# A change to a kernel

A Trainium2 kernel in raw Bass for eight cores. Each change is traced through the code before it is run; then its result is given, and at the end why.

## The inputs

From the reference program:

~~~python
D_MODEL = 1024
BATCH = 16
SEQ = 2048
DEPTH = 2
CHUNK = 64
N_A_LAYERS = DEPTH // 2
N_B_LAYERS = DEPTH - N_A_LAYERS
GMLP_BLOCK = 128
GMLP_WIDTH = D_MODEL
GMLP_GROUPS = 8
GMLP_GROUP_DIM = GMLP_WIDTH // GMLP_GROUPS
N_HEADS = 16
HEAD_DIM = D_MODEL // N_HEADS
LEFT_CHUNKS = 8
BAND = (LEFT_CHUNKS + 1) * CHUNK
PAD = LEFT_CHUNKS * CHUNK
REL_CLIP = 128
REL_SIZE = 2 * REL_CLIP + 1
D_FF = ((8 * D_MODEL // 3 + 127) // 128) * 128
CONV_WIDTH = 3
EPS = 1e-6
NEG_INF = -1e30
def setup_inputs(seed: int = 0) -> dict:
    key = jax.random.key(seed)
    ks = jax.random.split(key, 20)
    nrm = lambda k, shape, s: jax.random.normal(k, shape, jnp.float32) * s
    gain = lambda k, shape: 1.0 + nrm(k, shape, 0.02)
    HD = N_HEADS * HEAD_DIM
    return {
        "x": nrm(ks[0], (BATCH, SEQ, D_MODEL), 1.0),
        "a_norm_g": gain(ks[1], (N_A_LAYERS, D_MODEL)),
        "a_w_in": nrm(ks[2], (N_A_LAYERS, D_MODEL, 2 * GMLP_WIDTH), D_MODEL ** -0.5),
        "a_v_norm_g": gain(ks[3], (N_A_LAYERS, GMLP_WIDTH)),
        "a_w_s": nrm(ks[4], (N_A_LAYERS, GMLP_GROUPS, GMLP_BLOCK, GMLP_BLOCK), GMLP_BLOCK ** -0.5),
        "a_b_s": 1.0 + nrm(ks[5], (N_A_LAYERS, GMLP_GROUPS, GMLP_BLOCK), 0.01),
        "a_w_out": nrm(ks[6], (N_A_LAYERS, GMLP_WIDTH, D_MODEL), GMLP_WIDTH ** -0.5),
        "kv_norm_g": gain(ks[7], (D_MODEL,)),
        "w_kv": nrm(ks[8], (D_MODEL, 2 * HD), D_MODEL ** -0.5),
        "b_norm_g": gain(ks[9], (N_B_LAYERS, D_MODEL)),
        "b_w_q": nrm(ks[10], (N_B_LAYERS, D_MODEL, HD), D_MODEL ** -0.5),
        "b_rel_bias": nrm(ks[11], (N_B_LAYERS, N_HEADS, REL_SIZE), 0.5),
        "b_w_o": nrm(ks[12], (N_B_LAYERS, HD, D_MODEL), HD ** -0.5),
        "f_norm_g": gain(ks[13], (DEPTH, D_MODEL)),
        "f_w_in": nrm(ks[14], (DEPTH, D_MODEL, 2 * D_FF), D_MODEL ** -0.5),
        "f_conv_w": nrm(ks[15], (DEPTH, CONV_WIDTH, 2 * D_FF), CONV_WIDTH ** -0.5),
        "f_conv_b": nrm(ks[16], (DEPTH, 2 * D_FF), 0.01),
        "f_w_down": nrm(ks[17], (DEPTH, D_FF, D_MODEL), D_FF ** -0.5),
        "final_norm_g": gain(ks[18], (D_MODEL,)),
    }
~~~

## The kernel

This version passes the check below. Parts that the changes do not touch are left out, as marked.

~~~python
import numpy as np
from contextlib import ExitStack
import concourse.bass as bass
import concourse.mybir as mybir
from concourse.bass_utils import run_bass_kernel_spmd
F32 = mybir.dt.float32
BF16 = mybir.dt.bfloat16
AF = mybir.ActivationFunctionType
ALU = mybir.AluOpType
D = 1024
NTOK = 4096
SEQ = 2048
DFF = 2816
EPS = 1e-6
SB_BYTES = 212000
# ... lines 16 to 25 stand in the diff
        self.es = es
        self.big = es.enter_context(nc.sbuf_tensor("big", [128, SB_BYTES // 2], BF16))
        self.ps = es.enter_context(nc.psum_tensor("ps", [128, 4096], F32))
        self.psb = self.ps.bitcast(BF16)
        self.off = ZONE_C
# ... lines 31 to 36 stand in the diff
        self.g_q = self.const([8], F32)
        self.cb = self.const([16], F32)
        self.ncb = self.const([16], F32)
        self.row_gain = self.const([1024], F32)
        self.junk = self.const([1024], BF16)
        self.identf = self.at(ZONE_W + 21 * 4096, [128], F32)
        self.s_ident = self.sem("ident_step")
        self.s_ga = self.sem("a_gain_in")
        self.s_par = self.sem("params_in")
        self.s_scaled = self.sem("params_scaled")
    def sem(self, name):
        return self.es.enter_context(self.nc.semaphore(name))
    def sems(self, name, n):
        return [self.sem("%s%d" % (name, i)) for i in range(n)]
    def const(self, shape, dtype):
        start = self.off
        self.off += (int(np.prod(shape)) * (4 if dtype == F32 else 2) + 31) // 32 * 32
        assert self.off <= SB_BYTES, "SBUF overflow: %d" % self.off
        return self.at(start, shape, dtype)
    def at(self, start, shape, dtype):
        nbytes = int(np.prod(shape)) * (4 if dtype == F32 else 2)
        ap = self.big[:, start // 2: start // 2 + nbytes // 2]
        if dtype == F32:
            ap = ap.bitcast(F32)
        if len(shape) == 2:
            ap = ap.rearrange("p (a b) -> p a b", a=shape[0], b=shape[1])
        elif len(shape) == 3:
            ap = ap.rearrange("p (a b c) -> p a b c", a=shape[0], b=shape[1], c=shape[2])
        return ap
    def bank(self, b, n=512):
        return self.ps[:, b * 512: b * 512 + n]
    def bank_bf(self, b):
        return self.psb[:, b * 1024:(b + 1) * 1024].rearrange("p (k t) -> p k t", k=8, t=128)
    def unit(self, u):
        return self.ps[:, u * 1024:(u + 1) * 1024]
    def pe_transposes(self, e, src, bank):
        ins = None
        for k in range(8):
            ins = e.transpose(out=self.psb[:, bank * 1024 + k * 128: bank * 1024 + (k + 1) * 128],
                              in_=src[:, k * 128:(k + 1) * 128], identity=self.ident)
        return ins
    def dve_gain_copy(self, e, out, bank, gain):
        return e.tensor_tensor(out=out, in0=self.bank_bf(bank), in1=gain.unsqueeze(2).to_broadcast([128, 8, 128]),
                               op=ALU.mult)
    def pool_consts(self, e):
        e.memset(self.identf, 0.0).then_inc(self.s_ident, 1)
        e.wait_ge(self.s_ident, 1)
        e.affine_select(out=self.identf, in_=self.identf, pattern=[[-1, 128]], compare_op=ALU.not_equal,
                        fill=1.0, base=0, channel_multiplier=1).then_inc(self.s_ident, 1)
# ... lines 86 to 93 left out
    def sp_params(self, e, w):
        e.dma_start(out=self.g_a, in_=w["a_gcol"][:, :]).then_inc(self.s_ga, 16)
        for l in range(2):
            e.dma_start(out=self.g_f[l], in_=w["f_gcol%d" % l][:, :]).then_inc(self.s_par, 16)
            e.dma_start(out=self.cw[l].rearrange("p a b -> p (a b)"), in_=w["f_cw%d" % l][:, :]).then_inc(self.s_par, 16)
# ... lines 99 to 101 left out
class Power:
    def __init__(self, core, name):
        self.core = core
        self.st = core.const([4, 4], F32)
# ... lines 106 to 110 left out
    def pool_power(self, e, n):
        st = self.st[:, n % 4, :]
        e.wait_ge(self.summed, n + 1)
        e.tensor_scalar(out=st[:, 1:2], in0=st[:, 0:1], scalar1=1.0 / D, scalar2=EPS, op0=ALU.mult,
                        op1=ALU.add).then_inc(self.meaned, 1)
# ... lines 116 to 120 left out
class Rows:
    def __init__(self, core, h_d):
        self.core, self.h_d = core, h_d
        self.hn = [core.at(ZONE_X + 4096 * i, [1024], F32) for i in range(2)]
        self.hr = [core.at(ZONE_X + 8192 + 4096 * i, [1024], F32) for i in range(2)]
        self.xn = [core.at(ZONE_X + 16384 + 2048 * i, [1024], BF16) for i in range(4)]
        self.hnT_at = ZONE_X + 24576
# ... lines 128 to 133 left out
        self.s_hnT = core.sem("hnT")
# ... lines 135 to 162 left out
    def pe_transpose(self, e, m, bank):
        e.wait_ge(self.s_xn, m + 1)
        self.core.pe_transposes(e, self.xn[m % 4], bank).then_inc(self.s_T, 1)
    def pe_pair(self, e, ring, pair):
        u = ring.pe_wait(e, "T", pair)
        self.pe_transpose(e, 2 * pair, 2 * u)
        self.pe_transpose(e, 2 * pair + 1, 2 * u + 1)
class Ring:
# ... lines 171 to 173 left out
    def use(self, sem, value, *what):
        self.turn[what] = len(self.taken)
        self.taken.append((sem, value))
    def unit(self, *what):
        return self.turn[what] % 4
    def pe_wait(self, e, *what):
        r = self.turn[what]
        if r >= 4:
            e.wait_ge(*self.taken[r - 4])
        return r % 4
class PhaseA:
    NTL = NTOK // 256
    def __init__(self, core, rows, ring, w):
        self.core, self.rows, self.ring, self.w = core, rows, ring, w
        c = core
        self.Wu = c.at(ZONE_D, [8, 1024], BF16)
        self.Wv = c.at(ZONE_D + 16384, [8, 1024], BF16)
        self.Wo_a = c.at(ZONE_D + 32768, [6, 1024], BF16)
        self.v = [c.at(ZONE_G + 4096 * i, [1024], F32) for i in range(2)]
        self.prod = c.at(ZONE_G + 8192, [8, 256], BF16)
        self.wsT = c.at(ZONE_G + 12288, [8, 128], BF16)
        self.bsb = c.at(ZONE_G + 14336, [8, 128], F32)
        self.Wo_b = c.at(ZONE_G + 18432, [2, 1024], BF16)
        self.u = c.at(ZONE_G + 22528, [8, 256], F32)
        self.vn = [c.at(ZONE_G + 30720 + 2048 * i, [1024], BF16) for i in range(2)]
        self.hnT = c.at(rows.hnT_at, [8, 256], BF16)
        self.wsb = c.at(ZONE_W + 21 * 4096 + 2048, [8, 128], BF16)
# ... lines 201 to 211 left out
        self.s_V = c.sem("a_V")
# ... lines 213 to 219 left out
        ring.use(rows.s_hnT, 2, "T", 0)
        self.count_uv(0)
        ring.use(self.s_wsT, 1, "wsT")
        ring.use(rows.s_hnT, 4, "T", 1)
        for t in range(self.NTL):
            ring.use(self.s_prod, 2 * t + 1, "S", t, 0)
            ring.use(self.s_prod, 2 * t + 2, "S", t, 1)
            if t + 1 < self.NTL:
                self.count_uv(t + 1)
            ring.use(rows.s_hnT, 2 * (t + 2) + 2, "T", t + 2)
            ring.use(self.s_h, 2 * t + 1, "O", t, 0)
            ring.use(self.s_h, 2 * t + 2, "O", t, 1)
    def count_uv(self, t):
        self.ring.use(self.s_u, 2 * t + 1, "U", t, 0)
        self.ring.use(self.s_u, 2 * t + 2, "U", t, 1)
        self.ring.use(self.s_v, 2 * t + 1, "V", t, 0)
        self.ring.use(self.s_v, 2 * t + 2, "V", t, 1)
    def ps(self, *what):
        return self.core.unit(self.ring.unit(*what))
# ... lines 239 to 254 left out
    def pe_wsT(self, e):
        u = self.ring.pe_wait(e, "wsT")
        e.wait_ge(self.s_ws, 16)
        for g in range(8):
            ins = e.transpose(out=self.core.psb[:, u * 2048 + g * 128: u * 2048 + (g + 1) * 128],
                              in_=self.wsb[:, g, :], identity=self.core.ident)
        ins.then_inc(self.s_wsT_pe, 1)
    def pe_U(self, e, t):
        e.wait_ge(self.rows.s_hnT, 2 * t + 2)
        for s in range(2):
            u = self.ring.pe_wait(e, "U", t, s)
            if t == 0:
                e.wait_ge(self.s_wu[s], 16)
            for fl in range(4):
                f = 4 * s + fl
                out = self.core.ps[:, u * 1024 + fl * 256: u * 1024 + (fl + 1) * 256]
                for k in range(8):
                    ins = e.matmul(out, lhsT=self.Wu[:, k, f * 128:(f + 1) * 128], rhs=self.hnT[:, k, :],
                                   start=(k == 0), stop=(k == 7))
            ins.then_inc(self.s_U, 1)
    def pe_V(self, e, t):
        if t == 0:
            e.wait_ge(self.s_wv, 32)
        for b in range(2):
            u = self.ring.pe_wait(e, "V", t, b)
            for half in range(2):
                for k in range(8):
                    ins = e.matmul(self.core.bank(2 * u + half), lhsT=self.hnT[:, k, b * 128:(b + 1) * 128],
                                   rhs=self.Wv[:, k, half * 512:(half + 1) * 512], start=(k == 0), stop=(k == 7))
            ins.then_inc(self.s_V, 1)
    def pe_S(self, e, t):
# ... lines 286 to 288 left out
        for s in range(2):
            u = self.ring.pe_wait(e, "S", t, s)
            for gl in range(4):
                g = 4 * s + gl
                for b in range(2):
                    at = u * 1024 + gl * 256 + b * 128
                    ins = e.matmul(self.core.ps[:, at:at + 128], lhsT=self.vn[b][:, g * 128:(g + 1) * 128],
                                   rhs=self.wsT[:, g, :], start=True, stop=True)
            ins.then_inc(self.s_S, 1)
    def pe_O(self, e, t):
# ... lines 299 to 301 left out
        for b in range(2):
            u = self.ring.pe_wait(e, "O", t, b)
            for half in range(2):
                for k in range(8):
                    ins = e.matmul(self.core.bank(2 * u + half), lhsT=self.prod[:, k, b * 128:(b + 1) * 128],
                                   rhs=self.Wo(k)[:, half * 512:(half + 1) * 512], start=(k == 0), stop=(k == 7))
            ins.then_inc(self.s_O, 1)
# ... lines 309 to 322 left out
    def act_u(self, e, t, s):
# ... lines 324 to 326 left out
        e.activation(out=self.u[:, 4 * s:4 * s + 4, :].rearrange("p a b -> p (a b)"), in_=self.ps("U", t, s),
                     func=AF.Gelu_apprx_tanh).then_inc(self.s_u, 1)
    def act_v(self, e, t, b):
        m = 2 * t + b
        e.wait_ge(self.s_V, m + 1)
        if t >= 1:
            e.wait_ge(self.s_vn, m - 1)
        e.activation(out=self.v[b], in_=self.ps("V", t, b), func=AF.Gelu_apprx_tanh).then_inc(self.s_v, 1)
# ... lines 335 to 338 left out
    def dve(self, e, f0):
# ... lines 340 to 342 left out
        self.dve_hnT(e, 0)
        c.dve_scale_params(e)
        e.wait_ge(self.s_wsT_pe, 1)
        e.tensor_copy(out=self.wsT, in_=c.bank_bf(2 * self.ring.unit("wsT"))).then_inc(self.s_wsT, 1)
# ... lines 347 to 349 left out
        self.dve_vn(e, 0, 0)
        self.dve_hnT(e, 1)
        self.dve_vn(e, 0, 1)
        for t in range(self.NTL):
            self.dve_bias(e, t, 0)
            self.dve_bias(e, t, 1)
            self.dve_prod(e, t, 0)
            self.dve_prod(e, t, 1)
            if t + 1 < self.NTL:
                self.dve_vn(e, t + 1, 0)
# ... lines 360 to 369 stand in the diff
            self.dve_residual(e, t, 1)
    def dve_hnT(self, e, t):
        u = self.ring.unit("T", t)
        e.wait_ge(self.s_V, 2 * t)
        for b in range(2):
            e.wait_ge(self.rows.s_T, 2 * t + b + 1)
            self.core.dve_gain_copy(e, self.hnT[:, :, b * 128:(b + 1) * 128], 2 * u + b,
                                    self.core.g_a).then_inc(self.rows.s_hnT, 1)
    def dve_vn(self, e, t, b):
        m = 2 * t + b
# ... lines 380 to 382 left out
    def dve_bias(self, e, t, s):
        ps = self.ps("S", t, s).rearrange("p (g b i) -> p g b i", g=4, b=2, i=128)
        bias = self.bsb[:, 4 * s:4 * s + 4, :].unsqueeze(2).to_broadcast([128, 4, 2, 128])
        e.wait_ge(self.s_S, 2 * t + s + 1)
        e.tensor_tensor(out=ps, in0=ps, in1=bias, op=ALU.add).then_inc(self.s_Sb, 1)
    def dve_prod(self, e, t, s):
# ... lines 389 to 392 left out
        e.tensor_tensor(out=self.prod[:, 4 * s:4 * s + 4, :].rearrange("p a b -> p (a b)"),
                        in0=self.ps("S", t, s), in1=self.u[:, 4 * s:4 * s + 4, :].rearrange("p a b -> p (a b)"),
                        op=ALU.mult).then_inc(self.s_prod, 1)
    def dve_residual(self, e, t, b):
# ... lines 397 to 400 left out
        e.tensor_tensor(out=hr, in0=self.ps("O", t, b), in1=hr, op=ALU.add).then_inc(self.s_h, 1)
    def pool(self, e, f0):
# ... lines 403 to 421 left out
        for t in range(self.NTL):
            if 1 <= t <= 11:
# ... lines 424 to 426 left out
                f0.pool_win(e, 2 * t - 2)
                f0.pool_win(e, 2 * t - 1)
            self.rows.power.pool_power(e, 2 * (t + 2))
            self.rows.power.pool_power(e, 2 * (t + 2) + 1)
            if t + 1 < self.NTL:
                self.vnorm.pool_power(e, 2 * (t + 1))
                self.vnorm.pool_power(e, 2 * (t + 1) + 1)
        e.wait_ge(self.s_U, 2 * self.NTL)
        for q in range(0, 4):
            f0.pool_wd(e, q)
        e.wait_ge(self.s_V, 2 * self.NTL)
# ... lines 438 to 443 stand in the diff
        rows, w = self.rows, self.w
        rows.sp_norm(e, 0)
        rows.sp_norm(e, 1)
        self.core.sp_params(e, w)
        e.dma_start(out=self.gvb, in_=w["a_v_norm_g"].partition_broadcast(128)).then_inc(self.s_row, 16)
        e.dma_start(out=self.bsb.rearrange("p a b -> p (a b)"),
                    in_=w["a_b_s"][0].partition_broadcast(128)).then_inc(self.s_row, 16)
        rows.sp_norm(e, 2)
        rows.sp_norm(e, 3)
        rows.sp_norm(e, 4)
# ... lines 454 to 463 left out
class PhaseF:
    TT = 512
    NTL = NTOK // 512
    SQUARE_AT = {3: 0, 8: 1, 13: 2, 18: 3}
    SCALE_AT = {5: 0, 10: 1, 15: 2, 20: 3}
    WD_PIECES = 11
    def __init__(self, core, rows, w, l):
        self.core, self.rows, self.w, self.l = core, rows, w, l
        self.final = l == 1
        self.base = (32, 96)[l]
        c = core
        n = "f%d_" % l
        TT, NTL = self.TT, self.NTL
        if l == 0:
            at = [ZONE_W + 4096 * q for q in range(22)]
# ... lines 479 to 500 stand in the diff
        self.s_s0 = c.sem(n + "tap0")
        self.s_silu = c.sem(n + "silu")
        self.s_prod = c.sem(n + "prod")
        self.s_D = c.sem(n + "D")
        self.s_res = c.sem(n + "residual")
        self.s_fin = c.sem(n + "final") if self.final else None
        self.s_gfb = c.sem(n + "final_gain_in") if self.final else None
        if l == 0:
            self.win_first = {0: (self.s_win[0], 16 * 22)}
        else:
            self.win_first = {0: (self.s_win[0], 16 * 5), 4: (self.s_win[1], 16 * 4), 8: (self.s_win[2], 16 * 4),
                              12: (self.s_win[3], 16 * 4), 16: (self.s_win[4], 16 * 6)}
    def count(self, ring):
# ... lines 514 to 521 stand in the diff
                    pair = self.pair_ahead(t, b)
                    ring.use(self.rows.s_hnT, 2 * pair + 2, "T", pair)
    def pair_ahead(self, t, b):
        pair = self.base // 2 + 2 * (t + 1) + b
        if b < 2 and t + 1 < self.NTL or b == 0 and not self.final:
            return pair
        return None
    def up_weight(self, j, half, k):
        p = self.piece[2 * (j // 2) + half]
        if p is None:
            return self.split[j % 2][:, k, :]
# ... lines 533 to 542 stand in the diff
                self.pe_up(e, t, j)
            for b in range(4):
                self.pe_down(e, t, b)
                if self.pair_ahead(t, b) is not None:
# ... lines 547 to 563 stand in the diff
        if t == 0 and b == 0:
            e.wait_ge(self.s_wd, 16 * self.WD_PIECES)
        if b == 0:
            e.wait_ge(self.s_prod, 22 * t + 20)
        for k in range(22):
            if b == 0 and k == 20:
                e.wait_ge(self.s_prod, 22 * (t + 1))
            for half in range(2):
                ins = e.matmul(self.core.bank(2 * u + half), lhsT=self.gated[:, k, b * 128:(b + 1) * 128],
                               rhs=self.Wd[:, k, half * 512:(half + 1) * 512], start=(k == 0), stop=(k == 21))
        ins.then_inc(self.s_D, 1)
    def act(self, e, acc_free):
        e.wait_ge(self.core.s_par, 16 * 7)
        e.wait_ge(*acc_free)
        for t in range(self.NTL):
            for j in range(22):
# ... lines 580 to 583 left out
                m = self.base + 4 * (t + 1)
                if j in self.SQUARE_AT and (t + 1 < self.NTL or not self.final):
                    self.rows.act_square(e, m + self.SQUARE_AT[j])
                if j in self.SCALE_AT and (t + 1 < self.NTL or not self.final):
                    self.rows.act_scale(e, m + self.SCALE_AT[j])
            self.act_silu(e, t, 21)
            if self.final:
                for b in range(4):
                    m = 4 * t + b
                    e.wait_ge(self.s_res, m + 1)
                    if m >= 1:
                        e.wait_ge(self.fnorm.summed, m)
                    self.fnorm.act_square(e, m, self.rows.hr[m % 2], self.core.junk)
# ... lines 597 to 612 stand in the diff
            for j in range(22):
                self.dve_taps(e, t, j, 0)
# ... lines 615 to 626 stand in the diff
                    attention.dve_hnT(e, 0, 1, 2 * u + 1, (self.s_up, 44 * self.NTL))
                if self.final and b >= 1:
# ... lines 629 to 661 stand in the diff
        h = self.rows.hr[m % 2]
        e.wait_ge(self.rows.s_hr[m % 2], 16 * (m // 2 + 1))
        e.wait_ge(self.s_D, 4 * t + b + 1)
        e.tensor_tensor(out=h, in0=self.ps("D", t, b), in1=h, op=ALU.add).then_inc(self.s_res, 1)
    def dve_final(self, e, t, b):
        m = 4 * t + b
        h = self.rows.hr[m % 2]
        if m == 0:
            e.wait_ge(self.s_gfb, 16)
        e.wait_ge(self.fnorm.ready, m + 1)
        e.scalar_tensor_tensor(out=h, in0=h, scalar=self.fnorm.value(m), in1=self.gfb, op0=ALU.mult,
                               op1=ALU.mult).then_inc(self.s_fin, 1)
    def pool(self, e, gated_free, attention):
        e.wait_ge(*gated_free)
# ... lines 676 to 683 stand in the diff
                    attention.pool_weight(e, j // 4 - 1, (self.s_up, 44 * t + 2 * j))
            self.pool_prod(e, t, 21)
# ... lines 686 to 691 stand in the diff
        src = self.w["f_w_in%d" % self.l][:, col:col + 256].rearrange("(k p) n -> p k n", p=128)
        group = min((q + 3) // 4 - 1, 4) if self.final and q > 4 else 0
        if self.piece[q] is not None:
            e.dma_start(out=self.piece[q], in_=src).then_inc(self.s_win[group], 16)
        else:
            for part in range(2):
                e.dma_start(out=self.split[part], in_=src[:, :, part * 128:(part + 1) * 128]).then_inc(
                    self.s_win[group], 16)
    def pool_wd(self, e, q):
        e.dma_start(out=self.Wd[:, 2 * q:2 * q + 2, :],
                    in_=self.w["f_w_down%d" % self.l][256 * q:256 * (q + 1), :].rearrange(
                        "(a p) n -> p a n", a=2, p=128)).then_inc(self.s_wd, 16)
    def pool_prod(self, e, t, j):
        n = t * 22 + j
# ... lines 706 to 712 stand in the diff
        for t in range(self.NTL):
            m = self.base + 4 * t
            ahead = t + 1 < self.NTL or not self.final
            if ahead:
                rows.sp_norm(e, m + 4)
                rows.sp_norm(e, m + 5)
            rows.sp_residual(e, m)
            rows.sp_residual(e, m + 1)
            if ahead:
                rows.sp_norm(e, m + 6)
                rows.sp_norm(e, m + 7)
            if t + 1 == self.NTL and not self.final:
                attention.sp_bias(e, (self.s_up, 44 * t + 40))
# ... lines 726 to 730 left out
class PhaseB:
    NTL = NTOK // 256
    PER_SEQ = SEQ // 256
# ... lines 734 to 738 left out
    SPARE = {3: ("OT", 0), 4: ("OT", 1), 6: ("T", 0), 7: ("T", 1)}
    SECOND = [("T", 0), ("T", 1)]
    TAIL = [("OT", 0), ("OT", 1), ("wo", 0), ("wo", 1), ("wo", 2), ("wo", 3)]
    AHEAD = {"K": 1, "Q": 1, "V": 1, "T": 2, "OT": -1, "wo": -1}
# ... lines 743 to 745 left out
    def __init__(self, core, rows, ring, w, f0):
        self.core, self.rows, self.w, self.f0 = core, rows, w, f0
        c = core
        self.W = [c.at(ZONE_W + 16384 * i, [8, 1024], BF16) for i in range(4)]
        self.Wk, self.Wq, self.Wv, self.Wo = self.W
        self.KT = c.at(ZONE_W + 65536, [8, 1024], BF16)
        self.btile = c.at(ZONE_W + 65536, [16, 2, 128], F32)
        self.E = c.at(ZONE_W + 81920, [16, 2, 128], BF16)
        self.V = c.at(ZONE_D, [8, 16, 66], BF16)
        self.Qz = [c.at(ZONE_D + 16896 + 8192 * i, [8, 512], BF16) for i in range(2)]
        self.PT = [c.at(ZONE_D + 33280 + 5120 * i, [2560], BF16) for i in range(2)]
        self.O_sb = [c.at(ZONE_G + 22528 + 4096 * i, [2, 1024], BF16) for i in range(2)]
        self.OT = c.at(ZONE_G + 30720, [8, 256], BF16)
        self.hnT_kv = c.at(rows.hnT_at, [8, 256], BF16)
        self.hnT_q = c.at(rows.hnT_at + 4096, [8, 256], BF16)
        self.rc = [c.const([4], F32) for _ in range(2)]
# ... lines 762 to 768 left out
        self.s_pV = c.sem("b_pV")
# ... lines 770 to 772 left out
        self.s_V = c.sem("b_V")
# ... lines 774 to 788 left out
        self.before = {u: ring.taken[n - 1 - (n - 1 - u) % 4] for u in range(4)}
# ... lines 790 to 805 left out
        for t in range(self.NTL):
            for p in self.SPARE:
                if self.spare(t, p) is not None:
# ... lines 809 to 815 left out
    def in_range(self, name, tt):
        return 0 <= tt < self.NTL + (2 if name == "T" else 0)
    def taken_out(self, name, tt, q):
        return {"T": (self.rows.s_hnT, self.BASE + 2 * tt + q + 1), "K": (self.s_K, 4 * tt + q + 1),
                "Q": (self.s_Q_act, 2 * tt + q + 1) if q < 2 else (self.s_Q_dve, 2 * tt + q - 1),
                "V": (self.s_V, 4 * tt + q + 1), "OT": (self.s_OT, 2 * tt + q + 1),
# ... lines 822 to 852 left out
    def masks_before(self, t):
        return 8 * sum(1 for m in self.masked if m < t)
    def pe(self, e):
# ... lines 856 to 858 left out
        for t in range(self.NTL):
            for p in range(8):
# ... lines 861 to 864 left out
                if self.spare(t, p) is not None:
# ... lines 866 to 871 left out
    def pe_beside(self, e, work, t):
        for name, q in work:
# ... lines 874 to 879 left out
            if name in ("T", "OT"):
# ... lines 881 to 884 left out
            if name == "Q":
                e.wait_ge(self.rows.s_hnT, self.BASE + 2 * tt + 2)
                self.pe_cols(e, b, self.Wq, self.hnT_q, q).then_inc(self.s_pQ, 1)
            if name == "V":
                self.pe_rows(e, b, self.hnT_kv, self.Wv, q).then_inc(self.s_pV, 1)
# ... lines 890 to 892 left out
    def pe_transpose(self, e, name, tt, q, bank):
        if name == "T":
            self.rows.pe_transpose(e, self.BASE + 2 * tt + q, bank)
        else:
            e.wait_ge(self.s_O, 8 * (tt + 1))
            self.core.pe_transposes(e, self.O_sb[tt % 2][:, q, :], bank).then_inc(self.s_pOT, 1)
    def pe_cols(self, e, b, W, src, q):
        for prl in range(2):
            pr = 2 * q + prl
            for k in range(8):
                ins = e.matmul(self.core.bank(b)[:, prl * 256:(prl + 1) * 256], lhsT=W[:, k, pr * 128:(pr + 1) * 128],
                               rhs=src[:, k, :], start=(k == 0), stop=(k == 7))
        return ins
    def pe_rows(self, e, b, src, W, q):
        blk, half = q // 2, q % 2
        for k in range(8):
            ins = e.matmul(self.core.bank(b), lhsT=src[:, k, blk * 128:(blk + 1) * 128],
                           rhs=W[:, k, half * 512:(half + 1) * 512], start=(k == 0), stop=(k == 7))
        return ins
    def pe_score(self, e, t, p, g):
# ... lines 913 to 927 left out
        base = self.score_at(n)
        Q = self.Qz[t % 2][:, p, :]
        Qb = Q.rearrange("p (a b) -> p a b", a=2, b=256)
        for r, place in self.blocks(t, g):
            K = self.KT[:, p, self.key_rows(t, r)]
            if g < 2:
                ins = e.matmul(self.core.ps[:, base + place * 512: base + (place + 1) * 512], lhsT=K, rhs=Q,
                               start=True, stop=True)
            else:
                b = 1 if r == 1 else 0
                out = self.core.ps[:, base + place * 256: base + (place + 1) * 256].rearrange(
                    "p (a b) -> p a b", a=2, b=128)
                ins = e.matmul(out, lhsT=K, rhs=Qb[:, :, b * 128:(b + 1) * 128], start=True, stop=True)
        ins.then_inc(self.s_S, 1)
    def pe_pv(self, e, n):
        t, p = n // 8, n % 8
        PT = self.PT[n % 2]
        i = t % self.PER_SEQ
        if p == 0:
            e.wait_ge(self.s_V, 4 * t + 4)
# ... lines 948 to 955 left out
        for b in range(2):
            keys = [r for r in ((0, -1, -2, -3, -4), (1, 0, -1, -2, -3))[b] if 2 * i + r >= 0]
            for odd in range(2):
                at = self.pv_at(n) + (2 * b + odd) * 66
                for r in keys:
# ... lines 961 to 966 left out
                    ins = e.matmul(self.core.ps[:, at:at + 65], lhsT=PT[:, col:col + 128],
                                   rhs=self.V[:, (2 * t + r) % 8, 2 * p + odd, 0:65],
                                   start=(r == keys[0]), stop=(r == keys[-1]))
        ins.then_inc(self.s_pv, 1)
    def act_E(self, e):
        e.wait_ge(self.core.s_scaled, 2)
        e.wait_ge(self.s_btile, 16)
        e.wait_ge(self.f0.s_up, 44 * self.f0.NTL)
# ... lines 975 to 994 left out
    def q_parts(self, t, q):
        src = self.core.bank(self.bank_of("Q", t, q)).rearrange("p (a b) -> p a b", a=2, b=256)
        dst = self.Qz[t % 2][:, 2 * q:2 * q + 2, :].rearrange("p a (o b) -> p a o b", o=2, b=256)
        return [(dst[64 * o:64 * o + 64, :, o, :], src[64 * o:64 * o + 64]) for o in range(2)]
    def act_Q(self, e, t, q):
        e.wait_ge(self.s_pQ, 4 * t + q + 1)
        if t < 2 and q == 0:
            e.wait_ge(self.f0.s_D, 4 * self.f0.NTL)
        for dst, src in self.q_parts(t, q):
            ins = e.activation(out=dst, in_=src, func=AF.Copy)
        ins.then_inc(self.s_Q_act, 1)
    def act_exp(self, e, t, p, g):
# ... lines 1007 to 1010 left out
        base = self.score_at(n)
        places = [place for _, place in self.blocks(t, g)]
# ... lines 1013 to 1017 left out
        e.activation(out=self.PT[pair % 2][:, g * 1024 + a: g * 1024 + z], in_=self.core.ps[:, base + a: base + z],
                     func=AF.Exp).then_inc(self.s_exp, 1)
    def dve(self, e, f1):
        for key in self.BESIDE:
            self.dve_beside(e, self.BESIDE[key], -1, f1)
        self.dve_beside(e, self.SECOND, -1, f1)
        for t in range(self.NTL):
            for p in range(8):
                self.dve_mul(e, t, p, 0)
                self.dve_beside(e, self.BESIDE[p, 0], t, f1)
                if self.spare(t, p) is not None:
                    self.dve_transposed(e, *self.spare(t, p), self.spare_bank(t, p), f1)
                self.dve_mul(e, t, p, 2)
                self.dve_beside(e, self.BESIDE[p, 1], t, f1)
# ... lines 1032 to 1034 left out
        self.dve_beside(e, self.TAIL, self.NTL, f1)
    def dve_hnT(self, e, tt, q, bank, free):
        cols = slice(q * 128, (q + 1) * 128)
        e.wait_ge(*free)
        e.wait_ge(self.rows.s_T, self.BASE + 2 * tt + q + 1)
        if tt == 0 and q == 0:
            e.wait_ge(self.core.s_scaled, 2)
        self.core.dve_gain_copy(e, self.hnT_kv[:, :, cols], bank, self.core.g_kv).then_inc(self.s_hkv, 1)
        self.core.dve_gain_copy(e, self.hnT_q[:, :, cols], bank, self.core.g_q).then_inc(self.rows.s_hnT, 1)
    def dve_beside(self, e, work, t, f1):
        c = self.core
        for name, q in work:
# ... lines 1047 to 1050 left out
            if name in ("T", "OT"):
                self.dve_transposed(e, name, tt, q, b, f1)
            if name == "K":
# ... lines 1054 to 1057 left out
                e.tensor_copy(out=self.KT[:, 2 * q:2 * q + 2, n * 128:n * 128 + 256],
                              in_=c.bank(b).rearrange("p (a b) -> p a b", a=2, b=256)).then_inc(self.s_K, 1)
            if name == "Q" and q >= 2:
                e.wait_ge(self.s_pQ, 4 * tt + q + 1)
                if tt < 2 and q == 2:
                    e.wait_ge(self.f0.s_D, 4 * self.f0.NTL)
                for dst, src in self.q_parts(tt, q):
                    ins = e.tensor_copy(out=dst, in_=src)
                ins.then_inc(self.s_Q_dve, 1)
            if name == "V":
                blk, half = (2 * tt + q // 2) % 8, q % 2
                e.wait_ge(self.s_pV, 4 * tt + q + 1)
                e.tensor_copy(out=self.V[:, blk, 8 * half:8 * half + 8, 0:64],
                              in_=c.bank(b).rearrange("p (a b) -> p a b", a=8, b=64)).then_inc(self.s_V, 1)
            if name == "wo":
                m = self.BASE + 2 * tt + q // 2
                h = self.rows.hr[m % 2][:, (q % 2) * 512:(q % 2 + 1) * 512]
                e.wait_ge(self.rows.s_hr[m % 2], 16 * (m // 2 + 1))
                e.wait_ge(self.s_wo, 4 * tt + q + 1)
                e.tensor_tensor(out=h, in0=c.bank(b), in1=h, op=ALU.add).then_inc(self.s_h, 1)
    def dve_transposed(self, e, name, tt, q, bank, f1):
        if name == "OT":
            e.wait_ge(self.s_pOT, 2 * tt + q + 1)
            e.tensor_copy(out=self.OT[:, :, q * 128:(q + 1) * 128], in_=self.core.bank_bf(bank)).then_inc(self.s_OT, 1)
# ... lines 1082 to 1090 stand in the diff
        if t == 0 and p == 0 and g == 0:
            e.wait_ge(self.s_E, 17)
        e.wait_ge(self.s_exp, self.score[t, p, g] + 1)
        if g == 0:
            near = PT[:, 0:512]
            e.tensor_tensor(out=near, in0=near, in1=E.rearrange("p a o b -> p (a o b)"), op=ALU.mult)
            if t % self.PER_SEQ >= 1:
                far = PT[:, 512:1024].rearrange("p (a b) -> p a b", a=2, b=256)[:, :, 0:128]
                e.tensor_tensor(out=far, in0=far, in1=E[:, :, 1, :], op=ALU.mult)
        else:
            own = PT[:, 2048:2304].rearrange("p (a b) -> p a b", a=2, b=128)
            e.tensor_tensor(out=own, in0=own, in1=E[:, :, 0, :], op=ALU.mult).then_inc(self.s_P, 1)
    def dve_normalize(self, e, n):
        t, p = n // 8, n % 8
        pO = self.core.ps[:, self.pv_at(n):self.pv_at(n) + 264].rearrange("p (a b) -> p a b", a=4, b=66)
# ... lines 1106 to 1117 left out
    def pool_weight(self, e, i, free):
        src = (self.w["w_kv"][:, 0:1024], self.w["b_w_q"], self.w["w_kv"][:, 1024:2048], self.w["b_w_o"])[i]
        e.wait_ge(*free)
# ... lines 1121 to 1123 left out
    def pool(self, e, f1):
        e.wait_ge(self.f0.s_D, 4 * self.f0.NTL)
# ... lines 1126 to 1135 left out
        for q in range(5):
            f1.pool_win(e, q)
        for t in range(self.NTL):
            for p in range(8):
# ... lines 1140 to 1143 left out
                if t == self.NTL - 2 and p == 3:
                    e.wait_ge(self.s_pK, 4 * self.NTL)
                    for q in range(5, 9):
                        f1.pool_win(e, q)
                if t == self.NTL - 2 and p == 5:
                    e.wait_ge(self.s_pQ, 4 * self.NTL)
                    for q in range(9, 13):
                        f1.pool_win(e, q)
                if t == self.NTL - 2 and p == 7:
                    e.wait_ge(self.s_pV, 4 * self.NTL)
                    for q in range(13, 17):
                        f1.pool_win(e, q)
# ... lines 1156 to 1161 stand in the diff
            f1.pool_wd(e, q)
    def pool_mask(self, e, t, p):
        PT = self.PT[(8 * t + p) % 2]
        e.wait_ge(self.s_exp, self.score[t, p, 1] + 1)
        e.memset(PT[0:64, 1536:2048].rearrange("p (a b) -> p a b", a=2, b=256)[:, :, 192:256], 0.0)
        e.wait_ge(self.s_exp, self.score[t, p, 2] + 1)
        e.memset(PT[0:64, 2304:2560].rearrange("p (a b) -> p a b", a=2, b=128)[:, :, 64:128],
                 0.0).then_inc(self.s_mask, 1)
    def sp_bias(self, e, free):
        e.wait_ge(*free)
        e.dma_start(out=self.btile.rearrange("p a b c -> p (a b c)"), in_=self.w["btile"][:, :]).then_inc(self.s_btile, 16)
    def sp(self, e, f1):
        rows = self.rows
        e.dma_start(out=f1.gfb, in_=self.w["final_g"].partition_broadcast(128)).then_inc(f1.s_gfb, 16)
# ... lines 1176 to 1198 left out
def build_program():
    nc = bass.Bass("TRN2", target_bir_lowering=False)
    with ExitStack() as es:
# ... lines 1202 to 1207 left out
        core = Core(nc, es)
        rows = Rows(core, [hin_d] + mid + [hout_d])
        ring = Ring([])
        a = PhaseA(core, rows, ring, w)
        f0 = PhaseF(core, rows, w, 0)
        f0.count(ring)
        b = PhaseB(core, rows, ring, w, f0)
        f1 = PhaseF(core, rows, w, 1)
        f1.count(Ring(b.units_after()))
        with nc.Block() as block:
            @block.tensor
            def _(e):
                a.pe(e)
                f0.pe(e)
                b.pe(e)
                f1.pe(e)
            @block.scalar
            def _(e):
                a.act(e)
                f0.act(e, (a.s_prod, 2 * a.NTL))
                b.act_E(e)
                b.act(e)
                f1.act(e, (b.s_wo, 4 * b.NTL))
            @block.vector
            def _(e):
                a.dve(e, f0)
                f0.dve(e, b)
                b.dve(e, f1)
                f1.dve(e, b)
            @block.gpsimd
            def _(e):
                a.pool(e, f0)
                f0.pool(e, (a.s_O, 2 * a.NTL), b)
                b.pool(e, f1)
                f1.pool(e, (b.s_P, 8 * b.NTL), b)
            @block.sync
            def _(e):
                a.sp(e)
                f0.sp(e, b)
                b.sp(e, f1)
                f1.sp(e, b)
# ... lines 1249 to 1251 left out
def host_layout(inputs):
    f = lambda a: np.ascontiguousarray(np.asarray(a, dtype=np.float32))
    gcol = lambda g: f(np.asarray(g).reshape(8, 128).T)
    W = {}
# ... lines 1256 to 1285 left out
def kernel(**inputs):
    x = np.ascontiguousarray(np.asarray(inputs["x"], dtype=np.float32))
    W = host_layout(inputs)
# ... lines 1289 to 1291 left out
    for c in range(N_CORES):
        m = {"hin": np.ascontiguousarray(x[2 * c:2 * c + 2].reshape(NTOK, D))}
        for n, _ in INPUTS:
# ... lines 1295 to 1298 left out
    out = np.stack([hc.reshape(2, SEQ, D) for hc in h], axis=0).reshape(16, SEQ, D)
    return out.astype(np.float32)
~~~

## The check

Each version is built for the chip and then run in the instruction-level simulator with its race detector on. The run must end, and the outputs must be finite and agree with the reference within bounds. A version can fail by a data race, a semaphore race, a deadlock, NaN or inf, wrong values, a read of memory that it has not written, or a refusal by the build. The simulator fills memory that was never written with NaN and refuses most reads of bytes that still belong to an earlier tile.

## Change 1, to the kernel above

~~~diff
--- before.py
+++ after.py
@@ -16,10 +16,10 @@
 N_CORES = 8
 NB = NTOK // 128
 ZONE_W = 0
-ZONE_X = ZONE_W + 22 * 4096
-ZONE_D = ZONE_X + 6 * 4096 + 8256
+ZONE_X = ZONE_W + 22 * 4096 + 64
+ZONE_D = ZONE_X + 6 * 4096 + 8192
 ZONE_G = ZONE_D + 45056
-ZONE_C = ZONE_G + 34816
+ZONE_C = ZONE_G + 34816 + 64
 class Core:
     def __init__(self, nc, es):
         self.nc = nc
@@ -31,6 +31,7 @@
         self.ident = self.const([128], BF16)
         self.neghalf = self.const([2], F32)
         self.cw = [self.const([44, 4], F32) for _ in range(2)]
+        self.carry = [self.const([22, 2, 2], F32) for _ in range(2)]
         self.g_a = self.const([8], F32)
         self.g_f = [self.const([8], F32) for _ in range(2)]
         self.g_kv = self.const([8], F32)
@@ -360,10 +361,9 @@
             if t + 2 < self.NTL:
                 self.dve_hnT(e, t + 2)
             elif t + 2 == self.NTL:
-                f0.dve_halo(e, 0, (self.s_V, 2 * self.NTL))
-                f0.dve_hnT(e, 0, 0, self.ring.unit("T", t + 2))
+                f0.dve_hnT(e, 0, 0, self.ring.unit("T", t + 2), (self.s_V, 2 * self.NTL))
             else:
-                f0.dve_hnT(e, 0, 1, self.ring.unit("T", t + 2))
+                f0.dve_hnT(e, 0, 1, self.ring.unit("T", t + 2), (self.s_V, 2 * self.NTL))
             if t + 1 < self.NTL:
                 self.dve_vn(e, t + 1, 1)
             self.dve_residual(e, t, 0)
@@ -438,6 +438,7 @@
         for q in range(4, 8):
             f0.pool_wd(e, q)
         e.wait_ge(self.s_O, 2 * self.NTL)
+        f0.pool_zero(e)
         for q in range(8, 11):
             f0.pool_wd(e, q)
     def sp(self, e):
@@ -479,22 +480,24 @@
             gated, acc = ZONE_G, ZONE_G + 22528
         else:
             at = ([ZONE_G + 4096 * q for q in range(5)] + [ZONE_W + 4096 * q for q in range(12)]
-                  + [ZONE_G + 22528 + 4096 * q for q in range(3)] + [ZONE_W + 15 * 4096, None])
-            gated, acc = ZONE_W + 16 * 4096, ZONE_W + 12 * 4096
+                  + [ZONE_G + 22528 + 4096 * q for q in range(3)] + [ZONE_W + 15 * 4096 + 64, None])
+            gated, acc = ZONE_W + 16 * 4096 + 64, ZONE_W + 12 * 4096
         self.piece = [None if a is None else c.at(a, [8, 256], BF16) for a in at]
-        self.split = [c.at(ZONE_G + 20480, [8, 128], BF16), c.at(ZONE_W + 88064, [8, 128], BF16)] if l == 1 else None
+        self.split = [c.at(ZONE_G + 20480, [8, 128], BF16), c.at(ZONE_W + 88064 + 64, [8, 128], BF16)] if l == 1 else None
         self.Wd = c.at(ZONE_D, [22, 1024], BF16)
         self.gated = c.at(gated, [22, TT], BF16)
-        self.accU = [c.at(acc + 2048 * i, [TT], F32) for i in range(3)]
-        self.accG = [c.at(acc + 6144 + 2048 * i, [TT], F32) for i in range(3)]
-        self.hnT = c.at(rows.hnT_at, [8, TT + 2], BF16)
+        self.acc = [c.at(acc + 2 * 4 * (TT + 2) * i, [2, TT + 2], F32) for i in range(3)]
+        self.carry = c.carry
+        self.hnT = c.at(rows.hnT_at, [8, TT], BF16)
         self.cw = c.cw[l]
         self.gain = c.g_f[l]
         self.gfb = c.row_gain
         self.fnorm = Power(c, n + "fnorm") if self.final else None
         self.s_win = c.sems(n + "win_in", 5 if self.final else 1)
         self.s_wd = c.sem(n + "wd_in")
-        self.s_halo = c.sem(n + "halo")
+        self.s_tails = c.sem(n + "tails_zeroed")
+        self.s_kept = c.sem(n + "tail_kept")
+        self.s_carried = c.sem(n + "tail_added")
         self.s_up = c.sem(n + "up")
         self.s_ident = c.sem(n + "ident")
         self.s_s1 = c.sem(n + "tap1")
@@ -514,8 +517,7 @@
         self.ring = ring
         for t in range(self.NTL):
             for j in range(22):
-                ring.use(self.s_s0, 2 * (22 * t + j) + 1, self.l, "up", t, j, 0)
-                ring.use(self.s_s0, 2 * (22 * t + j) + 2, self.l, "up", t, j, 1)
+                ring.use(self.s_s0, 2 * (22 * t + j) + 2, self.l, "up", t, j)
             for b in range(4):
                 ring.use(self.s_res, 4 * t + b + 1, self.l, "D", t, b)
                 if self.pair_ahead(t, b) is not None:
@@ -533,10 +535,16 @@
         return p[:, k, (j % 2) * 128:(j % 2 + 1) * 128]
     def ps(self, *what):
         return self.core.unit(self.ring.unit(self.l, *what))
-    def shifted(self, t, j, half, shift):
-        return self.ps("up", t, j, half).rearrange("p (a b) -> p a b", a=2, b=512)[:, :, shift:shift + 256]
-    def halves(self, acc):
-        return acc.rearrange("p (a b) -> p a b", a=2, b=256)
+    def up_bank(self, t, j, half):
+        return self.core.bank(2 * self.ring.unit(self.l, "up", t, j) + half)
+    def starts(self, t):
+        return t % (SEQ // self.TT) == 0
+    def carries(self, t, j):
+        return 22 * sum(1 for s in range(t) if not self.starts(s)) + (0 if self.starts(t) else j + 1)
+    def is_kept(self, t):
+        return t + 1 < self.NTL and not self.starts(t + 1)
+    def keeps(self, t, j):
+        return 22 * sum(1 for s in range(t) if self.is_kept(s)) + j + 1
     def pe(self, e):
         for t in range(self.NTL):
             for j in range(22):
@@ -547,17 +555,14 @@
                     self.rows.pe_pair(e, self.ring, self.pair_ahead(t, b))
     def pe_up(self, e, t, j):
         if j == 0:
-            e.wait_ge(self.s_halo, t + 1)
             e.wait_ge(self.rows.s_hnT, self.base + 4 * (t + 1))
         if t == 0 and j in self.win_first:
             e.wait_ge(*self.win_first[j])
+        u = self.ring.pe_wait(e, self.l, "up", t, j)
         for half in range(2):
-            u = self.ring.pe_wait(e, self.l, "up", t, j, half)
-            for blk in range(2):
-                out = self.core.bank(2 * u + blk, 258)
-                for k in range(8):
-                    ins = e.matmul(out, lhsT=self.up_weight(j, half, k), rhs=self.hnT[:, k, blk * 256:blk * 256 + 258],
-                                   start=(k == 0), stop=(k == 7))
+            for k in range(8):
+                ins = e.matmul(self.core.bank(2 * u + half), lhsT=self.up_weight(j, half, k), rhs=self.hnT[:, k, :],
+                               start=(k == 0), stop=(k == 7))
             ins.then_inc(self.s_up, 1)
     def pe_down(self, e, t, b):
         u = self.ring.pe_wait(e, self.l, "D", t, b)
@@ -597,16 +602,18 @@
     def act_ident(self, e, t, j, half):
         n = t * 22 + j
         f = 22 * half + j
-        acc = (self.accU, self.accG)[half][n % 3]
         e.wait_ge(self.s_up, 2 * n + half + 1)
         if half == 0 and n >= 3:
             e.wait_ge(self.s_prod, n - 2)
-        e.activation(out=self.halves(acc), in_=self.shifted(t, j, half, 2), func=AF.Identity,
+        e.activation(out=self.acc[n % 3][:, half, 0:512], in_=self.up_bank(t, j, half), func=AF.Identity,
                      scale=self.cw[:, f, 2:3], bias=self.cw[:, f, 3:4]).then_inc(self.s_ident, 1)
     def act_silu(self, e, t, j):
         n = t * 22 + j
-        acc = self.accG[n % 3]
-        e.wait_ge(self.s_s0, 2 * n + 2)
+        acc = self.acc[n % 3][:, 1, 0:512]
+        if self.starts(t):
+            e.wait_ge(self.s_s0, 2 * n + 2)
+        else:
+            e.wait_ge(self.s_carried, self.carries(t, j))
         e.activation(out=acc, in_=acc, func=AF.Silu).then_inc(self.s_silu, 1)
     def dve(self, e, attention):
         for t in range(self.NTL):
@@ -615,12 +622,10 @@
                 self.dve_taps(e, t, j, 1)
                 if self.final and t >= 1 and j == 0:
                     self.dve_final(e, t - 1, 3)
-            if t + 1 < self.NTL:
-                self.dve_halo(e, t + 1)
             for b in range(4):
                 self.dve_residual(e, t, b)
                 if b < 2 and t + 1 < self.NTL:
-                    self.dve_hnT(e, t + 1, b, self.ring.unit("T", self.pair_ahead(t, b)))
+                    self.dve_hnT(e, t + 1, b, self.ring.unit("T", self.pair_ahead(t, b)), (self.s_up, 44 * (t + 1)))
                 elif b == 0 and not self.final:
                     u = self.ring.unit("T", self.pair_ahead(t, b))
                     attention.dve_hnT(e, 0, 0, 2 * u, (self.s_up, 44 * self.NTL))
@@ -629,33 +634,26 @@
                     self.dve_final(e, t, b - 1)
         if self.final:
             self.dve_final(e, self.NTL - 1, 3)
-    def dve_halo(self, e, t, free=None):
-        if free is not None:
-            e.wait_ge(*free)
-        if t >= 1:
-            e.wait_ge(self.s_up, 44 * t)
-        if t % (SEQ // self.TT) == 0:
-            e.memset(self.hnT[:, :, 0:2], 0.0).then_inc(self.s_halo, 1)
-        else:
-            e.wait_ge(self.rows.s_hnT, self.base + 4 * t)
-            e.tensor_copy(out=self.hnT[:, :, 0:2], in_=self.hnT[:, :, self.TT:self.TT + 2]).then_inc(self.s_halo, 1)
-    def dve_hnT(self, e, t, p, u):
+    def dve_hnT(self, e, t, p, u, free):
         for sub in range(2):
-            self.dve_hnT_block(e, t, 2 * p + sub, 2 * u + sub)
-    def dve_hnT_block(self, e, t, b, bank):
-        e.wait_ge(self.s_halo, t + 1)
+            self.dve_hnT_block(e, t, 2 * p + sub, 2 * u + sub, free)
+    def dve_hnT_block(self, e, t, b, bank, free):
+        e.wait_ge(*free)
         e.wait_ge(self.rows.s_T, self.base + 4 * t + b + 1)
-        self.core.dve_gain_copy(e, self.hnT[:, :, 2 + b * 128: 2 + (b + 1) * 128], bank,
+        self.core.dve_gain_copy(e, self.hnT[:, :, b * 128:(b + 1) * 128], bank,
                                 self.gain).then_inc(self.rows.s_hnT, 1)
     def dve_taps(self, e, t, j, half):
         n = t * 22 + j
         f = 22 * half + j
-        acc = self.halves((self.accU, self.accG)[half][n % 3])
+        acc = self.acc[n % 3][:, half, :]
+        bank = self.up_bank(t, j, half)
+        if n == 0 and half == 0:
+            e.wait_ge(self.s_tails, 1)
         e.wait_ge(self.s_ident, 2 * n + half + 1)
-        e.scalar_tensor_tensor(out=acc, in0=self.shifted(t, j, half, 1), scalar=self.cw[:, f, 1:2], in1=acc,
+        e.scalar_tensor_tensor(out=acc[:, 1:513], in0=bank, scalar=self.cw[:, f, 1:2], in1=acc[:, 1:513],
                                op0=ALU.mult, op1=ALU.add).then_inc(self.s_s1, 1)
         e.wait_ge(self.s_s1, 2 * n + half + 1)
-        e.scalar_tensor_tensor(out=acc, in0=self.shifted(t, j, half, 0), scalar=self.cw[:, f, 0:1], in1=acc,
+        e.scalar_tensor_tensor(out=acc[:, 2:514], in0=bank, scalar=self.cw[:, f, 0:1], in1=acc[:, 2:514],
                                op0=ALU.mult, op1=ALU.add).then_inc(self.s_s0, 1)
     def dve_residual(self, e, t, b):
         m = self.base + 4 * t + b
@@ -676,8 +674,10 @@
         for t in range(self.NTL):
             m = self.base + 4 * (t + 1)
             for j in range(22):
+                self.pool_carry(e, t, j)
                 if j >= 1:
                     self.pool_prod(e, t, j - 1)
+                self.pool_clear(e, t, j)
                 if j in self.SQUARE_AT and (t + 1 < self.NTL or not self.final):
                     self.rows.power.pool_power(e, m + self.SQUARE_AT[j])
                 if t + 1 == self.NTL and not self.final and j >= 4 and j % 4 == 0 and j <= 16:
@@ -686,6 +686,26 @@
             if self.final:
                 for b in range(4):
                     self.fnorm.pool_power(e, 4 * t + b)
+    def pool_zero(self, e):
+        for acc in self.acc:
+            ins = e.memset(acc[:, :, 512:514], 0.0)
+        ins.then_inc(self.s_tails, 1)
+    def pool_carry(self, e, t, j):
+        n = t * 22 + j
+        acc = self.acc[n % 3]
+        e.wait_ge(self.s_s0, 2 * n + 2)
+        if not self.starts(t):
+            e.wait_ge(self.s_kept, self.keeps(t - 1, j))
+            e.tensor_tensor(out=acc[:, :, 0:2], in0=acc[:, :, 0:2], in1=self.carry[(t - 1) % 2][:, j, :, :],
+                            op=ALU.add).then_inc(self.s_carried, 1)
+        if self.is_kept(t):
+            if t >= 2 and not self.starts(t - 1):
+                e.wait_ge(self.s_carried, self.carries(t - 1, j))
+            e.tensor_copy(out=self.carry[t % 2][:, j, :, :], in_=acc[:, :, 512:514]).then_inc(self.s_kept, 1)
+    def pool_clear(self, e, t, j):
+        if self.is_kept(t):
+            e.wait_ge(self.s_kept, self.keeps(t, j))
+        e.memset(self.acc[(t * 22 + j) % 3][:, :, 512:514], 0.0)
     def pool_win(self, e, q):
         i, half = q // 2, q % 2
         col = half * DFF + 256 * i
@@ -706,7 +726,7 @@
         e.wait_ge(self.s_silu, n + 1)
         if t >= 1 and j == 0:
             e.wait_ge(self.s_D, 4 * t)
-        e.tensor_tensor(out=self.gated[:, j, :], in0=self.accG[n % 3], in1=self.accU[n % 3],
+        e.tensor_tensor(out=self.gated[:, j, :], in0=self.acc[n % 3][:, 1, 0:512], in1=self.acc[n % 3][:, 0, 0:512],
                         op=ALU.mult).then_inc(self.s_prod, 1)
     def sp(self, e, attention):
         rows = self.rows
@@ -1082,9 +1102,7 @@
         elif tt < self.NTL:
             self.dve_hnT(e, tt, q, bank, (self.s_pV, 4 * tt))
         else:
-            if tt == self.NTL and q == 0:
-                f1.dve_halo(e, 0, (self.s_pV, 4 * self.NTL))
-            f1.dve_hnT_block(e, 0, 2 * (tt - self.NTL) + q, bank)
+            f1.dve_hnT_block(e, 0, 2 * (tt - self.NTL) + q, bank, (self.s_pV, 4 * self.NTL))
     def dve_mul(self, e, t, p, g):
         PT = self.PT[(8 * t + p) % 2]
         E = self.E[:, 2 * p:2 * p + 2, :, :]
@@ -1156,6 +1174,7 @@
         e.wait_ge(self.s_pv, 8 * self.NTL)
         e.wait_ge(self.s_P, 8 * self.NTL)
         e.wait_ge(self.s_wo, 4 * self.NTL)
+        f1.pool_zero(e)
         for q in range(17, 22):
             f1.pool_win(e, q)
         for q in range(f1.WD_PIECES):
~~~

### Trace

1. The hunks in order.
 - Zones: ZONE_X moves up 64 bytes, the hnT slot shrinks from 8256 to 8192, and 64 bytes are added after ZONE_G.
 - Core: `carry`, two [22,2,2] F32 constants.
 - PhaseA.dve: `dve_halo` goes and its wait moves into `f0.dve_hnT(..., free)`.
 - PhaseA.pool: `f0.pool_zero` after `s_O`.
 - PhaseF.__init__: `acc` becomes three [2,514] F32; hnT becomes [8,512]; layer 1 addresses move 64; `s_halo` is replaced by `s_tails`, `s_kept`, `s_carried`.
 - count: one ring unit per (t,j).
 - Helpers `up_bank`, `starts`, `carries`, `is_kept`, `keeps`.
 - pe_up: a full 512-column bank per half.
 - act_ident, act_silu, dve_taps: new acc views and waits.
 - Pool: `pool_zero`, `pool_carry`, `pool_clear`; pool_prod reads the new views.
 - PhaseB: halo call removed, `f1.pool_zero` added.

2. Space. ZONE_C = 90176 + 24576 + 8192 + 45056 + 34880 = 202880. Printed Core constants: 256 + 32 + 1408 + 704 (carry) + 160 + 128 + 4096 + 2048 = 8832, giving 211712. Each Power takes 64; `rows.power`, `vnorm` and `fnorm` bring 211904. `rc` adds 64: 211968. `assert self.off <= SB_BYTES` has 212000, so 32 bytes remain. Some constructor lines are left out, so a further constant there cannot be excluded; the printed ones fit.

3. Overlaps, layer 0. One acc is 2*514*4 = 4112 bytes, three are 12336. They run ZONE_G+22528 to +34864, below ZONE_C at +34880. hnT takes 8192 at ZONE_X+24576 and ends exactly at ZONE_D.

4. Overlaps, layer 1. acc: 49152 to 61488. piece[20]: 61504 to 65600. gated: 65600 to 88128. split[1]: 88128 to 90176 = ZONE_X. Inside the layer nothing collides. piece[20] now covers the first 64 bytes of KT (65536). Is KT still read then? pool_win(20) comes after `e.wait_ge(self.s_pv, 8 * self.NTL)`; the last pv matmul follows all scores on PE, and the skill page on TensorE says matmuls complete in program order. The bytes are free.

5. hnT reuse. Old guard: s_halo. New: `e.wait_ge(*free)` with `(self.s_up, 44 * (t + 1))`, the last up matmul of tile t. For t=0 of layer 0 it is `s_V` 2*NTL, at the same place in DVE's stream as the removed halo's wait, so no new cycle. For layer 1 it is `s_pV` 4*NTL, the halo's old wait; the blocks cover hnT_kv and hnT_q as before. The order of the last Q against the last V on PE lies in left-out tables, but neither the wait nor the covered range grows.

6. Ring and PSUM. `up` (t,j) takes one unit: bank 2u for half 0, 2u+1 for half 1. It is released at s_s0 2n+2, after both halves' taps. Each matmul output is 512 fp32, one full bank, with start at k=0. ACT reads a bank after s_up 2n+half+1; DVE reads it after s_ident 2n+half+1. No two engines share a bank at one time. At a tile's end the order is D0, T, D1, T, D2, D3; up(t+1,0) waits for D1's s_res, up(t+1,1) for the second T. Both come from DVE work that needs no later up. PhaseB's `before` is computed from `taken`, so it follows the new count.

7. Tap arithmetic. ident writes acc[0:512] = w2*x + bias. Tap 1 adds w1*x to [1:513], tap 0 adds w0*x to [2:514]. Then acc[512] = w1*x[511] + w0*x[510] and acc[513] = w0*x[511], provided the tail was 0. These are exactly the terms owed to tokens 0 and 1 of the next tile. Tap 0 waits for s_s1, so the overlapped in-place range is ordered. Each tap has one PSUM input, legal for DVE.

8. Who zeroes the tails before n=0? `pool_zero` writes all three and increments s_tails; `dve_taps` waits at n==0, half 0. In layer 0 these bytes held u and vn of PhaseA. The wait on s_O 2*NTL covers vn's readers, since S precedes O on PE. For u, pe_O's waits are left out, but O reads prod, made by the DVE instruction that reads u. In layer 1 the bytes are Wo's; `s_wo` 4*NTL stands before. The first two memsets carry no increment, but the GPSIMD page has every core work through instructions in order, so the third's completion covers them.

9. Who zeroes the tail for n=3 onward? Pool at j runs carry(j), prod(j-1), clear(j). Prod(n) follows clear(n), also for j=21 through the trailing pool_prod. ident(n+3) waits s_prod n+1, which includes prod(n); DVE then waits s_ident. By the same per-core order each core has cleared before its share of prod(n). Closed.

10. Counts. starts: t=0,4. is_kept: 0,1,2,4,5,6. keeps(0,0)=1, keeps(2,21)=66, keeps(4,0)=67, keeps(6,21)=132. carries(1,0)=1, carries(3,21)=66, carries(5,0)=67, carries(7,21)=132. Increments match one for one, all from Pool. t=4 adds no carry; t=3 and t=7 keep none, and their tails are simply cleared. Sequence boundaries are right.

11. Carry slots. t=2 writes carry[0], which t=1 read: wait carries(1,j). t=4 writes carry[0], read by t=3: wait carries(3,j). t=5 writes carry[1], last read at t=2: the explicit wait is skipped since starts(4), yet t=4's wait for at least 45 covers t=2's 44. t=6 waits for t=5's reader. Layer 1 reuses the slots after layer 0's last prod waited s_silu, which followed s_carried.

12. Do silu and prod see the carried values? silu waits carries(t,j), or s_s0 on a starting tile; prod waits s_silu. The carry add covers both halves in [:, :, 0:2], so U also has it. Tail copy and silu touch disjoint columns.

13. Cycle check. prod(n) now sits behind carry(n+1), which needs s_s0 of n+1, hence ident(n+1), hence prod(n-2). That prod sits behind carry(n-1), needing prod(n-4). Strictly descending. ACT's call order is in left-out lines; with silu(j-1) beside ident(j), as the trailing silu(21) indicates, silu(n-1) needs carry(n-1), behind prod(n-3) and so silu(n-3). No loop. For layer 1's fnorm, Pool reaches carry(t+1,0) after its powers, and dve_final(t,3) follows taps(t+1,0), which needs nothing from it.

14. After layer 0, O_sb and OT reuse the tails. clear(7,21) precedes prod(7,21), then s_D, then DVE's residual, then its writes. Ordered.

15. Weighing. No certain fault appears in the printed lines. The riskiest new access is DVE's read of acc[512:514] after Pool's memset, closed by `e.wait_ge(self.s_prod, n - 2)` with the clear placed ahead of the prod. The residual doubt is the 32-byte space margin with unseen constants. The forecast is a pass.

Verdict before the run: it passes the check (chance of passing: 86 in 100).

### Result

The version passed the check. It also gave the right result on a Trainium2 chip.

## Why change 1 passed

A near version failed with a data race:

~~~text
RaceCondition: Single-core race (core 0)
WRITE(big) without proper synchronization with prior op READ(big) which is Pool instruction #187, but this WRITE is only synchronized with Pool instructions through #183.
Prior Instruction I-31110 :  PL TensorCopy out=[dt.float32@big_set+51144:[[53000, 128], [1, 4]]] in=[dt.float32@big_set+48144:[[53000, 128], [514, 2], [1, 2]]]  update:S[f0_tail_kept]++1
Current Instruction I-31111 :  PL Memset out=[dt.float32@big_set+48144:[[53000, 128], [514, 2], [1, 2]]] mode=Const constant=0 
~~~

From that version to this one (the hunks that bear on the fault; 2 others are left out):

~~~diff
--- before.py
+++ after.py
@@ -673,7 +675,8 @@
             m = self.base + 4 * (t + 1)
             for j in range(22):
-                self.pool_tail(e, t, j)
+                self.pool_carry(e, t, j)
                 if j >= 1:
                     self.pool_prod(e, t, j - 1)
+                self.pool_clear(e, t, j)
                 if j in self.SQUARE_AT and (t + 1 < self.NTL or not self.final):
                     self.rows.power.pool_power(e, m + self.SQUARE_AT[j])
@@ -688,16 +691,20 @@
             ins = e.memset(acc[:, :, 512:514], 0.0)
         ins.then_inc(self.s_tails, 1)
-    def pool_tail(self, e, t, j):
+    def pool_carry(self, e, t, j):
         n = t * 22 + j
         acc = self.acc[n % 3]
-        tail = acc[:, :, 512:514]
         e.wait_ge(self.s_s0, 2 * n + 2)
         if not self.starts(t):
             e.wait_ge(self.s_kept, self.keeps(t - 1, j))
-            e.tensor_tensor(out=acc[:, :, 0:2], in0=acc[:, :, 0:2], in1=self.carry[:, j, :, :],
+            e.tensor_tensor(out=acc[:, :, 0:2], in0=acc[:, :, 0:2], in1=self.carry[(t - 1) % 2][:, j, :, :],
                             op=ALU.add).then_inc(self.s_carried, 1)
-        if t + 1 < self.NTL and not self.starts(t + 1):
-            e.tensor_copy(out=self.carry[:, j, :, :], in_=tail).then_inc(self.s_kept, 1)
-        e.memset(tail, 0.0)
+        if self.is_kept(t):
+            if t >= 2 and not self.starts(t - 1):
+                e.wait_ge(self.s_carried, self.carries(t - 1, j))
+            e.tensor_copy(out=self.carry[t % 2][:, j, :, :], in_=acc[:, :, 512:514]).then_inc(self.s_kept, 1)
+    def pool_clear(self, e, t, j):
+        if self.is_kept(t):
+            e.wait_ge(self.s_kept, self.keeps(t, j))
+        e.memset(self.acc[(t * 22 + j) % 3][:, :, 512:514], 0.0)
     def pool_win(self, e, q):
         i, half = q // 2, q % 2
~~~

The easiest place to break is the tail of one accumulator. Pool copies `acc[:, :, 512:514]` into `carry`, then zeroes the same bytes. In the passing version `pool_clear` first runs `e.wait_ge(self.s_kept, self.keeps(t, j))`, and the copy itself increments `s_kept`.

The near version had `e.memset(tail, 0.0)` straight after that copy, with no wait. Its message names exactly this pair: I-31110 reads 48144 with `[514, 2], [1, 2]`, and I-31111 writes the same pattern. In bytes 48144*4 = 192576, which is 168000+22528+2048, the tail of `acc[0]` in layer 0. The output 51144*4 = 204576 is the start of `carry`, so j=0. A kept tail of `acc[0]` at j=0 leaves t=0 or t=6, and Pool instruction #187 is far too early for t=6, so the pair is t=0, j=0.

The deciding rule comes from the message: the detector does not take program order on Pool as ordering a read before a later write, so the write needs a wait that covers instruction #187. The `s_s0` wait reached only #183. On t=3 and t=7 no copy runs, and the clear is covered by `e.wait_ge(self.s_s0, 2 * n + 2)`. The zero then reaches the next use through `s_prod`, which prod(n) raises after the clear.

The trace in hindsight. The forecast was right. Step 9 carries most of it: clear(n) stands before prod(n), and ident(n+3) waits `s_prod` n+1. Steps 10 and 11 recount correctly, including 66, 67, 132 and 45 against 44.

The trace never tested the copy against the clear that follows it on Pool, the pair the near run reports. It counted `keeps` but did not quote the wait in `pool_clear`, and its riskiest access was the later DVE read.

The build settles step 2's doubt about unseen constants; the printed ones end at 211968 of 212000. Steps 5, 8 and 13 leaned on left-out lines. No chip run of the near version is given.

To carry over. When a change makes Pool read a buffer and then overwrite it, look for a wait that covers the reader, or an explicit drain, before the overwrite. Program order on that queue did not satisfy the race detector here.
